# A change to a kernel

A Trainium2 kernel in raw Bass. Each change is traced through the code before it is run; then its result is given, and at the end why.

## The inputs

From the reference program:

~~~python
D_MODEL = 1024
BATCH = 1
SEQ = 256
DEPTH = 2
HEAD_DIM = 64
A_HEADS = 8
B_HEADS = 4
C_HEADS = 4
A_WIDTH = A_HEADS * HEAD_DIM
B_WIDTH = B_HEADS * HEAD_DIM
C_WIDTH = C_HEADS * HEAD_DIM
MIX_WIDTH = A_WIDTH + B_WIDTH + C_WIDTH
MOBA_BLOCK = 256
MOBA_TOPK = 3
MOBA_QCHUNK = 128
RET_CHUNK = 256
MLSTM_CHUNK = 128
PAD_MULT = 256
CONV_K = 4
RMS_EPS = 1e-6
HEAD_NORM_EPS = 1e-5
ROPE_BASE = 10000.0
SPLIT_SIZES = [A_WIDTH] * 4 + [B_WIDTH] * 4 + [C_WIDTH] * 5 + [C_HEADS, C_HEADS]
N_IN = sum(SPLIT_SIZES)
CTX_LEN = 256
GRID_W = 64
NA_HEADS = 6
NA_WIN_H = 8
NA_WIN_W = 16
NA_QBLK_W = 16
NA_KBLK_W = NA_QBLK_W + NA_WIN_W
SW_HEADS = 6
SW_KV_HEADS = 2
SW_WINDOW = 128
SW_BLOCK = 128
CONV_DIM = 256
CONV_WIDTH = 31
D_FF = 2816
EPS = 1e-6
NEG_INF = -1e30
N_BRANCH = 3
N_MOD = 9
A_DIM = NA_HEADS * HEAD_DIM
B_Q_DIM = SW_HEADS * HEAD_DIM
B_KV_DIM = SW_KV_HEADS * HEAD_DIM
IN_DIM = 3 * A_DIM + B_Q_DIM + 2 * B_KV_DIM + 2 * CONV_DIM + N_BRANCH * D_MODEL
def setup_inputs(seed=0):
    out = dict(first_inputs(seed))
    for name, value in second_inputs(seed + 1).items():
        if name != "x":
            out[name + "_2"] = value
    return out
def setup_inputs(seed=0):
    import zlib
    import numpy as np
    out = dict(_drawn_inputs(seed))
    spreads = {}
    factors = {'conv_b': 4.732,
     'ret_norm_w': 5.351,
     'mlstm_norm_w': 6.667,
     'b_gate_2': 8.0,
     'na_rpb_2': 8.0,
     'sw_sink_2': 8.0,
     'conv_dw_b_2': 6.837,
     'conv_ln_g_2': 3.577,
     'conv_ln_b_2': 8.0}
    for name, (base, spread) in spreads.items():
        noise = np.random.default_rng([zlib.crc32(name.encode()), seed]).standard_normal(out[name].shape)
        drawn = base * np.exp(spread * noise) if base else spread * noise
        out[name] = __import__('jax').numpy.asarray(drawn.astype(out[name].dtype))
    for name, factor in factors.items():
        out[name] = (out[name] * factor).astype(out[name].dtype)
    return out
~~~

## The kernel

This version passes the check below. Parts that the changes do not touch are left out, as marked.

~~~python
import concourse.bass as bass
from concourse import mybir
DEPTH = 2
D = 1024
NR = 5
NS = 3
HELD = 3
PARTS = {f: ((0, 8), (8, 6), (14, 8)) if f == 0 else ((0, 6), (6, 8), (14, 8)) for f in (0, 2, 3, 5)}
DENSE_BANKS = (0, 1, 2)
X_, C_ = 0, 1
NORMS = ((0, X_), (1, X_), (3, C_), (2, X_), (3, X_), (4, C_), (4, X_), (5, C_), (5, X_), (6, C_), (6, X_), (7, C_),
         (7, X_), (8, X_), (9, X_))
# ... lines 13 to 23 left out
        self.kind, self.l, self.i, self.bank, self.before, self.c0, self.n = kind, l, i, bank, before, c0, n
        self.halves = range(c0 // 256, (c0 + n + 255) // 256)
        self.cols = slice(c0, c0 + n)
def mix(**steps):
    out = []
    for name, n in steps.items():
        if name == "D":
            n *= 2
        out += [((2 * i + 1) / (2 * n), name) for i in range(n)]
    return [name for _, name in sorted(out, key=lambda x: x[0])]
def plan():
    U, S, T, order = [], [], [], []
    in_bank, ropes, att = {}, {}, {}
    turn = [0]
    def tile(kind, l, i, n, bank=None, c0=0):
        if bank is None:
            bank = DENSE_BANKS[turn[0] % len(DENSE_BANKS)]
            turn[0] += 1
        T.append(Tile(kind, l, i, bank, in_bank.get(bank), c0, n))
        in_bank[bank] = len(T) - 1
        return len(T) - 1
    def unit(src, mode, buf, stage, kb=0, first=True, last=True):
        U.append(Unit(src, mode, buf, stage, kb, first, last))
        return len(U) - 1
    def passes(units, halves):
        for c0, n in halves:
            for u, kind, l, i in units:
                S.append(Step(u, c0, n, [tile(kind, l, i, n, c0=c0)]))
    BOTH = ((256, 256), (0, 256))
    def feat(w, l, c0, nt, kind, buf, stage, n, i0=0, halves=None):
        us = [(unit((w, l, 0, 8, ((c0 + 128 * i, c0 + 128 * i + 128),)), "f", buf, stage), kind, l, i0 + i) for i in range(nt)]
        if halves:
            passes(us, halves)
        else:
            for u in us:
                passes([u], ((0, n),))
    def tokm(w, l, cols, kts, kind, buf, stage, nq, banks=None):
        ts = [tile(kind, l, q, sum(b - a for a, b in cols), banks and banks[q]) for q in range(nq)]
        k = 0
        for kt in kts:
            S.append(Step(unit((w, l, k, kt, cols), "t", buf, stage, k, k == 0, k + kt == 8), 0, nq, ts))
            k += kt
    def pairs(w, l, k0, kt, kind, buf, stage, kb, n, i0=0, nu=4):
        for i in range(i0, i0 + 2 * nu, 2):
            S.append(Step(unit((w, l, k0, kt, ((128 * i, 128 * i + 256),)), "f", buf, stage, kb), 0, n,
                          [tile(kind, l, i, n), tile(kind, l, i + 1, n)]))
    def hidden(f, l, name, j0, nj):
        us = []
        for j in range(j0, j0 + nj):
            us += [(f"w_ffn{name}_gu_2", 128 * j, "ga", j), (f"w_ffn{name}_gu_2", 2816 + 128 * j, "gb", j)]
        return [(unit((w, l, 0, 8, ((c, c + 128),)), "f", "H", 3 + f), kind, l, j) for w, c, kind, j in us]
    NORM = ["N"] * 10
    for l in range(DEPTH):
        order += ["0"] + (NORM if l else ["S", "S", "N", "H", "H"] + NORM[1:])
        feat("w_in", l, 3072, 4, "cp", "H1", l, 256)
        tokm("w_in", l, ((3584, 3840), (4352, 4360)), (3, 3, 2), "vcg", "H1", l, 2)
        order += mix(D=7, E=2) if l else mix(D=7)
        order += ["Q"] if l else ["K"]
        feat("w_in", l, 2048, 4, "pj", "H1", l, 256, 12)
        tokm("w_in", l, ((3840, 4096), (2560, 2816)), (2, 2, 2, 2), "cobv", "H1", l, 2)
        order += mix(D=8, M=8, E=1)
        feat("w_in", l, 2816, 2, "silu", "H1", l, 256, 16)
        order += mix(D=2, M=2, T=2)
# ... lines 87 to 123 stand in the diff
    order += mix(D=4) + ["1"]
    first = hidden(0, 0, "1", 2, PARTS[0][0][1] - 2)
    ctx(12)
    order += ["D", "D", "N"]
    order += ["D", "D", "N"]
    order += ["D", "N", "N", "D", "N", "N"] * 2
    order += ["D", "D", "N"]
    order += ["D", "D", "N"]
    order += ["D", "N", "D", "N"] + ["D", "N", "D", "N", "N"] * 2
    order += ["D"] * 6
    BORDER = ["("]
    BORDER += ["D", "V", "N", "D", "N", "V"]
    BORDER += ["D", "H", "N", "N", "D", "S", "N", "V"]
    BORDER += ["D", "H", "N", "N", "D", "N", "V"]
    BORDER += ["D", "N", "N", "S", "N", "H", "D", "N"]
    BORDER += ["D", "N", "N", "S", "D", "V", "N", "N"]
    BORDER += ["D", "N", "V", "D", "N", "N"]
    BORDER += ["D", "V", "N", "D"] + [")"] + ["D"] * 4
    def ffn(f, l, name, n, w, before, after):
        halves = BOTH if n == 512 else None
        alone = 2 * PARTS[0][0][1] if f == 0 else 0
        for h, (j0, nj) in enumerate(PARTS[f]):
            first = HELD if halves and h == 0 and f else 0
            us = hidden(f, l, name, j0, nj)
            if first:
                passes(us[:first], halves)
            for x in us[first:]:
                passes([x], ((0, 256 if alone and h == 0 else n),))
            held = HELD if halves and h == len(PARTS[f]) - 1 else 0
            us = [(unit((f"w_ffn{name}_down_2", l, j0, nj, ((128 * m, 128 * m + 128),)), "f", "G", (f, h)), f"dn{h}", l, m)
                  for m in range(8)]
            for x in us[:8 - held]:
                passes([x], ((0, n),))
            if held:
                passes(us[8 - held:], halves)
        nd = 44 + 24
        out = mix(D=alone, E=5) if alone else []
        nd -= before + after + alone
        return out + (mix(D=nd, E=w) if w else mix(D=nd))
    def mixer(l, last, norm):
        out = []
        nq = 256 if last else 512
        w = "w_in_2"
        def qa(tiles, halves):
            passes([(unit((w, l, 0, 8, ((128 * i, 128 * i + 128),)), "f", "H", norm), "qa", l, i) for i in tiles], halves)
# ... lines 169 to 180 left out
        out += mix(D=5 if last else 4) + ["K"]
# ... lines 182 to 186 left out
        feat(w, l, 1536, 1, "qb", "H", norm, 512, 3)
        for i in range(4):
            feat(w, l, 1792 + 128 * i, 1, "ua" if i < 2 else "ub", "H", norm, nq, i % 2)
            ropes[l, i] = T[tile("rope", l, i, 256)]
# ... lines 191 to 195 left out
        out += mix(D=nu, B=b0)
        for i in range(4):
            out += ["D", "D", "P"] + ["B"] * ((b1 * (i + 1)) // 4 - b1 * i // 4)
        out += mix(D=4, B=nb - b0 - b1, C=6)
# ... lines 200 to 210 left out
        out += ["F"] + mix(D=12, B=nb, C=17) + ["F"]
        out += mix(D=5, C=8)
        out += mix(D=7, L=3 * nq // 128)
        out += mix(D=8)
        if last:
            feat("w_out_2", l, 0, 8, "wo", "M", l, nq)
            return out + mix(D=8)
        feat("w_out_2", l, 0, 8 - HELD, "wo", "M", l, nq)
        us = [(unit(("w_out_2", l, 0, 8, ((128 * i, 128 * i + 128),)), "f", "M", l), "wo", l, i) for i in range(8 - HELD, 8)]
        passes(us, BOTH)
        return out + mix(D=8 - HELD)
    nw = 72 + 1 - 25
    B = ["D", "D"] * HELD
    order += ffn(0, 0, "1", 512, nw, 0, HELD) + B + BORDER
    order += mixer(0, False, 4) + B + BORDER
    order += ffn(2, 0, "2", 512, 73, HELD, HELD) + B + BORDER
    order += ffn(3, 1, "1", 512, 0, HELD, HELD) + B + BORDER
    order += mixer(1, True, 7) + NORM
    order += ffn(5, 1, "2", 256, 0, 0, 0) + NORM
    closed = {}
    for e, x in enumerate(S):
# ... lines 232 to 243 left out
    for name in order:
# ... lines 245 to 250 left out
        else:
            if name == "N":
# ... lines 253 to 266 left out
    order = out + ["V"] * (len(S) - n["V"])
    return U, S, T, order, ropes, att
# ... lines 269 to 271 left out
    def inc(self, *name):
        self.n += 1
        self.value[name] = self.n
        return self.sem, 1
    def same(self, *name):
        self.value[name] = self.n
    def at(self, *name):
        if not self.sealed:
            return self.sem, 0
        return self.sem, self.value[name]
# ... lines 282 to 284 left out
    def wait_ge(self, sem, value):
        if value > self.had.get(sem.name, 0):
            self.e.wait_ge(sem, value)
            self.had[sem.name] = value
class Counting:
    def then_inc(self, *a):
        return self
# ... lines 292 to 294 left out
    scalar_tensor_tensor = tensor_reduce = reciprocal = bn_stats = bn_aggr = memset = dma_start = op
def program(nc, t, out):
# ... lines 297 to 301 left out
    U, S, T, order, ROPE, ATT = plan()
# ... lines 303 to 315 left out
    MR = sb("MR", [128, 2, 16])
# ... lines 317 to 320 left out
    def at(name, off, shape, d=f32):
        return nc.alloc_sbuf_tensor_at(name, shape, d, offset=R0 + int(off * K))
# ... lines 323 to 334 left out
    AR = at("AR", 114, [128, 2, 1024])
# ... lines 336 to 348 left out
    HN = at("HN", 48.25, [128, 2, 80])
    JK1 = at("JK1", 49, [128, 1024], mybir.dt.bfloat16)
    NT1 = at("NT1", 42.5, [128, 4, 256])
    PJB = at("PJB", 52, [128, 12, 256])
# ... lines 353 to 357 left out
    P1 = at("P1", 99, [128, 2, 384])
# ... lines 359 to 362 left out
    ST1 = at("ST1", 104.5, [128, 256])
# ... lines 364 to 366 left out
    QB = at("QB", 56, [128, 4, 512])
# ... lines 368 to 371 left out
    CV = at("CV", 108.5, [128, 2, 512])
# ... lines 373 to 384 left out
    PS = [nc.alloc_psum_tensor(f"PS{i}", [128, 512], f32) for i in range(8)]
# ... lines 386 to 393 left out
    pa, aa, va = (signal(f"att1_{e}") for e in ("pe", "act", "dve"))
# ... lines 395 to 413 left out
    def heads(x, w):
        return x.rearrange("p (h d) -> p h d", d=w)
# ... lines 416 to 427 left out
    LAST1 = max(u for u in range(NU) if U[u].buf == "H1")
    def pj(i):
        return PJA[:, i, :] if i < 12 else PJB[:, i - 12, :]
    ROWS1 = (slice(0, 128), slice(128, 384))
# ... lines 432 to 435 left out
    def tensor_program(e):
# ... lines 437 to 439 left out
        def released(d):
            if d is None:
                return
            kind = T[d].kind
            if kind == "att":
                q.wait_ge(*va.at("yt", T[d].l, T[d].i))
                return
            if kind == "rope":
                q.wait_ge(*vp.at("rt", T[d].l, T[d].i))
                return
            if kind in ("vcg", "cp", "cobv", "pj", "va", "qa", "v2", "qb", "ua", "ub", "gt0", "gt1", "gt2"):
                q.wait_ge(*ad.at("ev", d))
            if kind not in ("cp", "cobv", "pj", "va", "qa", "v2", "qb", "ua", "ub", "gt0", "gt1", "gt2"):
                q.wait_ge(*vd.at("ev", d))
        def operand(un, k, halves):
            l, kk = un.stage, un.kb + k
            if un.buf == "H1":
# ... lines 457 to 466 left out
            if un.buf == "Y1":
                if kk < 4:
                    q.wait_ge(*va.at("y", l, kk))
# ... lines 470 to 483 left out
        def dense():
            for x in S:
# ... lines 486 to 489 left out
                for y, (j, k) in enumerate(todo):
# ... lines 491 to 493 left out
                    if k == 0 and un.first:
                        released(T[d].before)
# ... lines 496 to 498 left out
                    P = PS[T[d].bank]
                    a, z = un.first and k == 0, un.last and k == un.kt - 1
                    c = slice(128 * j, 128 * j + 128)
                    if un.mode == "f":
                        xh, xl = operand(un, k, T[d].halves)
                        m = T[d].cols
# ... lines 505 to 622 left out
        def retention():
            PO = PS[7]
            for l in range(DEPTH):
# ... lines 626 to 632 left out
                for h in range(5):
# ... lines 634 to 641 left out
                    if h > 0:
# ... lines 643 to 647 left out
                        S = PR[:, g % 2, :]
# ... lines 649 to 653 left out
                for _ in range(6):
                    yield
                for i in range(2):
                    P = PS[4 + i]
                    q.wait_ge(*vr.at("hn", l))
                    for x in range(2):
                        c = 256 * x + 128 * i
                        y = e.transpose(P[:, 128 * x:128 * x + 128], YT[:, c:c + 128], IDN)
                    y.then_inc(*pr.inc("y", l, i))
                    yield
        def attention1():
            for l in range(DEPTH):
                for i in range(6):
                    j = i - 2
                    if j >= 0:
                        d = ATT[l, j]
                        released(d.before)
                        P = PS[d.bank]
                        for y in range(2):
                            q.wait_ge(*ad.at("va", l, y))
                            for a in range(2):
                                q.wait_ge(*aa.at("pt", l, j, a))
                                c = 128 * j + 64 * a
                                z = mm(P[64 * a:64 * a + 64, 128 * y:256], VA[:, y, c:c + 64],
                                       PT1[:, a, 0:256] if y == 0 else PT1[:, a, 256:384], y == 0, y == 1)
                        z.then_inc(*pa.inc("v", l, j))
                    if i < 4:
                        if i:
                            q.wait_ge(*aa.at("exp", l, i - 1, 1, 1))
                        else:
                            q.wait_ge(*vr.at("yt", l, 1))
                        q.wait_ge(*ad.at("pj", l, i))
                        q.wait_ge(*ad.at("pj", l, 4 + i))
                        for x in range(2):
                            for a in range(2):
                                z = mm(PS[4 + 3 * a][:, ROWS1[x]], half(PJA, a)[:, i, 128 * x:128 * x + 128],
                                       half(PJA, a)[:, 4 + i, 0:128 * (x + 1)])
                        z.then_inc(*pa.inc("s", l, i))
                    j = i - 1
                    if 0 <= j < 4:
                        for a in range(2):
                            q.wait_ge(*va.at("n", l, j, a))
                            if j:
                                q.wait_ge(*aa.at("pt", l, j - 1, a))
                            for y in range(3):
# ... lines 699 to 704 stand in the diff
                n = len(jobs)
                for br in range(2):
                    for i in range(n + 2):
                        if i < n:
                            p, x = jobs[i]
                            if i or br:
                                q.wait_ge(*ab.at("exp", l, *((br, i - 1, 1) if i else (0, n - 1, 1))))
                            else:
                                q.wait_ge(*vn.at("h", 4 + 3 * l, 7, 0))
                            if br == 0:
                                Q_, K_ = QA[:, p, :], QA[:, 3 + p, :]
                                q.wait_ge(*ad.at("qa", l, p))
                                q.wait_ge(*ad.at("qa", l, 3 + p))
                            else:
                                Q_, K_ = QB[:, p, :], QB[:, 3, :]
                                q.wait_ge(*vp.at("ro", l, p))
                                q.wait_ge(*vp.at("ro", l, 3))
                            k0, kt = keys2(x)
                            for a in range(2):
                                z = mm(PS[4 + a][:, 0:128 * kt], half(Q_, a)[:, 128 * x:128 * x + 128],
                                       half(K_, a)[:, 128 * k0:128 * (k0 + kt)])
                            z.then_inc(*pb.inc("s", l, br, i))
                        j = i - 1
                        if 0 <= j < n:
                            for a in range(2):
                                q.wait_ge(*vb.at("n", l, br, j, a))
                                if j or br:
                                    q.wait_ge(*ab.at("pt", l, *((br, j - 1, a) if j else (0, n - 1, a))))
                                for y in range(keys2(jobs[j][1])[1]):
                                    z = e.transpose(PS[6 + a][:, 128 * y:128 * y + 128],
                                                    P2[:, 2 * (j % 2) + a, 128 * y:128 * y + 128], IDN)
                                z.then_inc(*pb.inc("t", l, br, j, a))
                        j = i - 2
                        if 0 <= j < n and jobs[j][1] % 2:
                            p, x = jobs[j]
                            k0, kt = keys2(x)
                            if j > 1 or br:
                                q.wait_ge(*vb.at("y", l, *((br, j - 2) if j > 1 else (0, n - 1))))
                            else:
                                q.wait_ge(*ad.at("v2", l, 3))
                            for y in range(kt):
                                q.wait_ge(*ad.at("v2", l, k0 + y))
                                for a in range(2):
                                    q.wait_ge(*ab.at("pt", l, br, j, a))
                                    c = 128 * p + 64 * a if br == 0 else 384 + 64 * a
# ... lines 750 to 762 left out
        def lnorm():
            for l in range(DEPTH):
                nt = 2 if l == DEPTH - 1 else 4
                for x in range(nt):
                    P = PS[4]
                    q.wait_ge(*ab.at("exp", l, 1, 3 * nt - 1, 1))
# ... lines 769 to 785 left out
        return dict(D=dense(), N=norm(), M=mlstm(), T=retention(), A=attention1(), B=attention2(), P=rope(), L=lnorm())
    def scalar_program(e):
# ... lines 788 to 810 left out
        def evictions():
            silu = [0]
            for e_ in S:
                un = U[e_.u]
                for d in e_.tiles if un.last else ():
                    x = T[d]
# ... lines 817 to 821 left out
                    elif x.kind == "vcg":
                        q.wait_ge(*pd.at("t", d))
                        af(VC[:, i, :, 0:64], heads(P[:, 0:256], 64), ACT.Copy).then_inc(*ad.inc("ev", d))
# ... lines 825 to 834 left out
                    elif x.kind == "silu":
                        s = silu[0]
                        silu[0] += 1
                        q.wait_ge(*pd.at("t", d))
                        if s >= 2:
                            q.wait_ge(*vd.at("silu", s - 2))
                        af(TM1[:, s % 2, 0:n], P[:, 0:n], ACT.Tanh, scale=0.5).then_inc(*ad.inc("tanh", d))
                    elif x.kind == "va":
                        q.wait_ge(*pd.at("t", d))
                        af(VA[:, i, :], P[:, :], ACT.Copy).then_inc(*ad.inc("ev", d))
                        ad.same("va", l, i)
# ... lines 846 to 964 left out
                    yield
                    yield
                    if c == 0:
                        q.wait_ge(*vm.at("ws0", l))
                        af(WS, WS, ACT.Exp).then_inc(*am.inc("ws", l))
                        yield
                        yield
                    else:
                        yield
                    yield
                for _ in range(5):
                    yield
                for i in range(2):
                    q.wait_ge(*vm.at("yt", l, i))
                    af(YH1[:, 6 + i, :], TM1[:, i, 256:512], ACT.Copy).then_inc(*am.inc("yh", l, i))
                    yield
        def retention():
            for l in range(DEPTH):
                for _ in range(15):
                    yield
                for i in range(2):
                    q.wait_ge(*vr.at("yt", l, i))
                    af(YH1[:, 4 + i, :], RT[:, :], ACT.Copy).then_inc(*ar.inc("yh", l, i))
                    yield
        def attention1():
            for l in range(DEPTH):
                for i in range(6):
                    j = i - 2
                    if j >= 0:
                        q.wait_ge(*va.at("yt", l, j))
                        af(YH1[:, j, :], RT[:, :], ACT.Copy).then_inc(*aa.inc("yh", l, j))
                    j = i - 1
                    if 0 <= j < 4:
                        for a in range(2):
                            q.wait_ge(*pa.at("t", l, j, a))
                            if j:
                                q.wait_ge(*pa.at("v", l, j - 1))
                            af(PT1[:, a, :], PS[5 + a][:, 0:384], ACT.Copy).then_inc(*aa.inc("pt", l, j, a))
                    if i < 4:
                        for a in range(2):
                            for x in range(2):
                                g = 4 * i + 2 * a + x
                                q.wait_ge(*va.at("m", l, i, a, 1))
                                if i:
# ... lines 1009 to 1014 stand in the diff
                jobs = jobs2(l)
                n = len(jobs)
                for br in range(2):
                    for i in range(n + 2):
                        j = i - 1
                        if 0 <= j < n:
                            x = jobs[j][1]
                            kt = keys2(x)[1]
                            c = slice(128 * (x % 2), 128 * (x % 2) + 128)
                            for a in range(2):
                                q.wait_ge(*pb.at("t", l, br, j, a))
                                if x % 2 == 0 and (j or br):
                                    q.wait_ge(*pb.at("v", l, *((br, j - 1) if j else (0, n - 1))))
                                af(PT2[:, a, 0:kt, c], heads(PS[6 + a][:, 0:128 * kt], 128), ACT.Copy).then_inc(
                                    *ab.inc("pt", l, br, j, a))
                        if i < n:
                            p, x = jobs[i]
                            nk = 128 * keys2(x)[1]
                            for a in range(2):
                                g = 2 * (n * br + i) + a
                                q.wait_ge(*vb.at("m", l, br, i, a))
                                if i >= 2 or br:
                                    q.wait_ge(*pb.at("t", l, *((br, i - 2, a) if i >= 2 else (0, n - 2 + i, a))))
                                af(P2[:, 2 * (i % 2) + a, 0:nk], PS[4 + a][:, 0:nk], ACT.Exp, bias=ST2[:, g:g + 1],
                                   acc=ST2[:, 64 + g:65 + g]).then_inc(*ab.inc("exp", l, br, i, a))
                                if br:
                                    y = 192 + 2 * i + a
                                    af(ST2[:, y:y + 1], vec("sink", 6 * l + p + 3 * a), ACT.Exp, bias=ST2[:, g:g + 1]).then_inc(
                                        *ab.inc("sink", l, i, a))
                        j = i - 2
                        if 0 <= j < n and jobs[j][1] % 2:
                            p, x = jobs[j]
                            q.wait_ge(*pb.at("v", l, br, j))
                            c = slice(128 * (x - 1), 128 * (x + 1))
                            af(YH2[:, 3 * br + p, c], PS[3][:, 0:256], ACT.Copy).then_inc(*ab.inc("yh", l, br, j))
                        yield
        def lnorm():
            for l in range(DEPTH):
                nt = 2 if l == DEPTH - 1 else 4
                for x in range(nt):
                    yield
                    yield
                    for i in range(2):
                        V = LT[:, 1, 256 + 128 * i:384 + 128 * i]
# ... lines 1059 to 1070 left out
        return dict(H=casts(), Q=ctx(), N=norm(), M=mlstm(), T=retention(), A=attention1(), B=attention2(), L=lnorm(), E=ada(), V=evictions())
    def vector_program(e):
# ... lines 1073 to 1075 left out
        def ts(o, a, s1, s2, op0, op1):
            if op1 is None:
                return e.tensor_scalar(o, a, s1, None, op0)
            return e.tensor_scalar(o, a, s1, s2, op0, op1)
# ... lines 1080 to 1098 left out
        def evictions():
            silu = [0]
            for e_ in S:
                un = U[e_.u]
                for d in e_.tiles if un.last else ():
                    x = T[d]
# ... lines 1105 to 1109 left out
                    elif x.kind == "cobv":
                        q.wait_ge(*ad.at("co", l, i))
                        ts(CO[:, i, :], CO[:, i, :], 0.5, 0.5, ALU.mult, ALU.add).then_inc(*vd.inc("co", l, i))
                    elif x.kind == "silu":
                        s = silu[0]
                        silu[0] += 1
                        q.wait_ge(*ad.at("tanh", d))
                        stt(pj(i), TM1[:, s % 2, 0:n], 1.0, P[:, 0:n], ALU.add, ALU.mult).then_inc(*vd.inc("ev", d))
                        vd.same("silu", s)
                        vd.same("pj", l, i)
                    elif x.kind == "o1":
# ... lines 1121 to 1159 left out
                    elif x.kind == "ub":
                        V = UT[:, 2, 0:n]
                        q.wait_ge(*ad.at("ub", l, i))
                        ts(V, V, 0.5, 0.5, ALU.mult, ALU.add).then_inc(*vd.inc("us", l, i))
# ... lines 1164 to 1182 left out
                if un.last and T[e_.tiles[0]].kind == "ob2":
                    for d in e_.tiles:
                        l, i, n = T[d].l, T[d].i, T[d].n
# ... lines 1186 to 1189 left out
        def norm():
            for j, s in NORMS:
                P, o = PS[norm_bank(j, s)], 2 * s
                q.wait_ge(*pn.at("ms", j, s))
                ts(SM[:, o:o + 2], P[:, 0:2], 1.0 / D, 1e-6, ALU.mult, ALU.add).then_inc(*vn.inc("v", j, s))
# ... lines 1195 to 1199 left out
                for i in range(2):
                    x = ts(DG[:, o + i, :], IDN, SM[:, 8 + o + i:9 + o + i], None, ALU.mult, None)
# ... lines 1202 to 1239 left out
        def head_norm(x, sig, l, src, dst, ready):
            S, A, V, R = HN[:, x, 0:48], HN[:, x, 48:64], HN[:, x, 64:72], HN[:, x, 72:80]
# ... lines 1242 to 1247 left out
            for g in range(8):
                q.wait_ge(*sig.at("bs", l, 7))
                y = e.bn_aggr(A[:, 2 * g:2 * g + 2], S[:, 6 * g:6 * g + 6])
# ... lines 1251 to 1255 left out
            ts(V, HN[:, x, 49:64:2], 1e-5, None, ALU.add, None).then_inc(*sig.inc("var", l))
            yield
            q.wait_ge(*(gm if x else gr).at("pow", l))
            for g in range(8):
                y = ts(dst(g), src(g), A[:, 2 * g:2 * g + 1], R[:, g:g + 1], ALU.subtract, ALU.mult)
            y.then_inc(*sig.inc("hn", l))
            yield
        def mlstm():
            P = PS[3]
            for l in range(DEPTH):
                for i in range(4):
                    A = PJB[:, 8 + i, :]
                    if i == 0:
                        ts(SM[:, 36:52], vec("conv_w", 16 * l, 16), 0.5, None, ALU.mult, None).then_inc(*vm.inc("hw", l))
                        ts(SM[:, 52:56], vec("conv_b", 4 * l, 4), 0.5, None, ALU.mult, None).then_inc(*vm.inc("hb", l))
                        ts(SM[:, 34:36], vec("mlstm_norm_w", 2 * l, 2), 0.5, None, ALU.mult, None).then_inc(*vm.inc("nw", l))
                        q.wait_ge(*vm.at("hb", l))
                    q.wait_ge(*ad.at("cp", l, i))
                    ts(A, CP[:, i, 0:256], SM[:, 36 + i:37 + i], SM[:, 52 + i:53 + i], ALU.mult, ALU.add).then_inc(
                        *vm.inc("c", l, i, 0))
                    for j in range(1, 4):
                        q.wait_ge(*vm.at("c", l, i, j - 1))
                        stt(A, CP[:, i, j:j + 256], SM[:, 36 + 4 * j + i:37 + 4 * j + i], A, ALU.mult, ALU.add).then_inc(
                            *vm.inc("c", l, i, j))
                    q.wait_ge(*am.at("t", l, i))
                    stt(A, CP[:, i, 3:259], 1.0, A, ALU.add, ALU.mult).then_inc(*vm.inc("q", l, i))
# ... lines 1282 to 1294 left out
                for c in range(2):
# ... lines 1296 to 1298 left out
                    for h in range(4):
                        y = ts(MI[:, 0, 128 * h:128 * h + 128], IDN, RR[:, c, h:h + 1], None, ALU.mult, None)
# ... lines 1301 to 1310 left out
                    rmax(MX, heads(M1, 128), False).then_inc(*vm.inc("mx", l, c))
                    yield
                    if c == 0:
                        rmax(RHO, heads(P[:, :], 128), False).then_inc(*vm.inc("rho0", l))
                        q.wait_ge(*vm.at("rho0", l))
                        ts(RHO, RHO, 0.0, None, ALU.max, None).then_inc(*vm.inc("rho", l))
                        q.wait_ge(*vm.at("rho", l))
                        tt(MS, BL, RHO, ALU.add).then_inc(*vm.inc("ms", l))
                        ts(UU[:, c, :], MX, 0.0, None, ALU.max, None).then_inc(*vm.inc("u", l, c))
# ... lines 1320 to 1323 left out
                    ts(NU_[:, c, :], UU[:, c, :], -1.0, None, ALU.mult, None).then_inc(*vm.inc("nu", l, c))
# ... lines 1325 to 1341 left out
                    if c == 0:
# ... lines 1343 to 1345 left out
                        for h in range(4):
                            y = ts(KT[:, 64 * h:64 * h + 64], P[:, 64 * h:64 * h + 64], WS[:, h:h + 1], 0.125, ALU.mult, ALU.mult)
# ... lines 1348 to 1369 left out
                    e.reciprocal(DN[:, c, :], DN[:, c, :]).then_inc(*vm.inc("dn", l, c))
# ... lines 1371 to 1379 left out
                for i in range(2):
                    V = TM1[:, i, 256:512]
                    q.wait_ge(*pm.at("y", l, i))
                    q.wait_ge(*vd.at("pj", l, 18 + i))
                    q.wait_ge(*vm.at("nw", l))
                    stt(V, PJB[:, 6 + i, :], SM[:, 34 + i:35 + i], P[:, 0:256], ALU.mult, ALU.mult).then_inc(*vm.inc("yt", l, i))
                    q.wait_ge(*am.at("yh", l, i))
                    tt(YL1[:, 6 + i, :], V, YH1[:, 6 + i, :].bitcast(f32), ALU.subtract).then_inc(*vm.inc("y", l, i))
                    yield
        def retention():
            PO = PS[7]
            for l in range(DEPTH):
                q.wait_ge(d_one, 48)
                ts(SM[:, 32:34], vec("ret_norm_w", 2 * l, 2), 0.5, None, ALU.mult, None).then_inc(*vr.inc("nw", l))
                for i in range(4):
                    P, A = PS[4 + i % 2], PJB[:, i, :]
                    q.wait_ge(*pr.at("ro", l, i))
                    if i:
                        q.wait_ge(*vr.at("ro", l, i - 1))
                    tt(RT[:, :], P[:, 0:256], CS1[:, 1, :], ALU.mult).then_inc(*vr.inc("rt", l, i))
                    tt(A, A, CS1[:, 0, :], ALU.mult).then_inc(*vr.inc("rc", l, i))
                    q.wait_ge(*vr.at("rc", l, i))
                    tt(A, A, RT[:, :], ALU.add).then_inc(*vr.inc("ro", l, i))
                    yield
                for h in range(5):
                    if h < 4:
                        q.wait_ge(*pr.at("sc", l, h))
                        if h >= 2:
                            q.wait_ge(*pr.at("pw", l, h - 2))
                        tt(PR[:, h % 2, :], PS[4 + h % 2][:, 0:384], DT[:, h, :], ALU.mult).then_inc(*vr.inc("sc", l, h))
                    yield
                yield from head_norm(0, vr, l, lambda g: PO[:, 64 * g:64 * g + 64], lambda g: YT[:, 64 * g:64 * g + 64],
                                     pr.at("pw", l, 3))
                yield
                for i in range(2):
                    q.wait_ge(*pr.at("y", l, i))
                    q.wait_ge(*vd.at("pj", l, 16 + i))
                    q.wait_ge(*vr.at("nw", l))
                    if i:
                        q.wait_ge(*vr.at("y", l, 0))
                    stt(RT[:, :], PJB[:, 4 + i, :], SM[:, 32 + i:33 + i], PS[4 + i][:, 0:256], ALU.mult, ALU.mult).then_inc(
                        *vr.inc("yt", l, i))
                    q.wait_ge(*ar.at("yh", l, i))
                    tt(YL1[:, 4 + i, :], RT[:, :], YH1[:, 4 + i, :].bitcast(f32), ALU.subtract).then_inc(*vr.inc("y", l, i))
                    yield
# ... lines 1425 to 1441 stand in the diff
                        q.wait_ge(*vd.at("pj", l, 8 + o))
                        if o:
                            q.wait_ge(*va.at("y", l, o - 1))
                        else:
                            q.wait_ge(*vr.at("y", l, 1))
                        stt(RT[:, :], PJA[:, 8 + o, :], 0.5, PS[ATT[l, o].bank][:, 0:256], ALU.mult, ALU.mult).then_inc(
                            *va.inc("yt", l, o))
                    if i < 4:
                        q.wait_ge(*pa.at("s", l, i))
                        for a in range(2):
                            P = PS[4 + 3 * a][:, 0:384]
                            stt(P, ALI[:, :], 2.0 ** -(2 * i + a + 1), P, ALU.mult, ALU.add).then_inc(*va.inc("b", l, i, a))
                        for a in range(2):
                            q.wait_ge(*va.at("b", l, i, a))
                            for x in range(2):
                                g = 4 * i + 2 * a + x
                                rmax(ST1[:, g:g + 1], PS[4 + 3 * a][:, ROWS1[x]], True).then_inc(*va.inc("m", l, i, a, x))
# ... lines 1459 to 1464 stand in the diff
                jobs = jobs2(l)
                n = len(jobs)
                for br in range(2):
                    for i in range(n + 2):
                        j = i - 1
                        if 0 <= j < n:
                            g = 2 * (n * br + j)
                            Z, Y = ST2[:, 64 + g:66 + g], ST2[:, 128 + g:130 + g]
                            if br:
                                q.wait_ge(*ab.at("sink", l, j, 1))
                                tt(Z, Z, ST2[:, 192 + 2 * j:194 + 2 * j], ALU.add).then_inc(*vb.inc("z", l, j))
                                q.wait_ge(*vb.at("z", l, j))
                            else:
                                q.wait_ge(*ab.at("exp", l, br, j, 1))
                            e.reciprocal(Y, Z).then_inc(*vb.inc("r", l, br, j))
                            q.wait_ge(*vb.at("r", l, br, j))
                            nk = 128 * keys2(jobs[j][1])[1]
                            for a in range(2):
                                P = P2[:, 2 * (j % 2) + a, 0:nk]
                                ts(P, P, Y[:, a:a + 1], None, ALU.mult, None).then_inc(*vb.inc("n", l, br, j, a))
                        if i < n:
                            p, x = jobs[i]
                            nk = 128 * keys2(x)[1]
                            q.wait_ge(*pb.at("s", l, br, i))
                            for a in range(2):
                                P = PS[4 + a]
                                if x < 2 and br == 0:
                                    q.wait_ge(*vk.at("bm", l))
                                    tt(P[:, 0:256], P[:, 0:256], BM[:, x, 2 * p + a, :], ALU.add).then_inc(*vb.inc("b", l, br, i, a))
                                elif x < 2:
                                    c = slice(128, 256) if x == 0 else slice(0, 128)
                                    tt(P[:, c], P[:, c], CAU if x == 0 else CAT, ALU.add).then_inc(*vb.inc("b", l, br, i, a))
                            for a in range(2):
                                P, g = PS[4 + a], 2 * (n * br + i) + a
                                M = ST2[:, g:g + 1]
                                if x < 2:
                                    q.wait_ge(*vb.at("b", l, br, i, a))
                                rmax(M, P[:, 0:nk], True).then_inc(*vb.inc("m" if br == 0 else "m0", l, br, i, a))
                            for a in range(2 if br else 0):
                                g, h = 2 * (n * br + i) + a, p + 3 * a
                                M = ST2[:, g:g + 1]
                                q.wait_ge(*vb.at("m0", l, br, i, a))
                                ts(M, M, SM[:, 56 + h:57 + h], None, ALU.min, None).then_inc(*vb.inc("m", l, br, i, a))
                        j = i - 2
                        if 0 <= j < n and jobs[j][1] % 2:
# ... lines 1510 to 1515 left out
        def rope():
            for l in range(DEPTH):
                q.wait_ge(d_cs2, 16)
                for i in range(4):
                    A, V = QB[:, i, 0:256], RT2[:, :]
# ... lines 1521 to 1524 left out
                    tt(A, A, CS2[:, 0, :], ALU.mult).then_inc(*vp.inc("rc", l, i))
                    q.wait_ge(*vp.at("rc", l, i))
                    tt(A, A, V, ALU.add).then_inc(*vp.inc("ro", l, i))
                    yield
        def conv():
            for l in range(DEPTH):
                n = 256 if l == DEPTH - 1 else 512
                for j in range(31):
                    for i in range(2):
                        A = CV[:, i, 0:n].rearrange("p (s n) -> p s n", n=256)
                        x = HP[:, i, 0:n // 256, j:j + 256]
                        w = vec("dw_w", 62 * l + 2 * j + i)
                        if j == 0:
                            q.wait_ge(*vd.at("hp", l, i))
                            ts(A, x, w, vec("dw_b", 2 * l + i), ALU.mult, ALU.add).then_inc(*vc.inc("c", l, j, i))
                        else:
                            q.wait_ge(*vc.at("c", l, j - 1, i))
                            stt(A, x, w, A, ALU.mult, ALU.add).then_inc(*vc.inc("c", l, j, i))
                    yield
        def lnorm():
            S6, MV = ST2[:, 240:246], ST2[:, 246:248]
            for l in range(DEPTH):
                nt = 2 if l == DEPTH - 1 else 4
                for x in range(nt):
# ... lines 1549 to 1554 left out
                    ts(SM[:, 16:17], MV[:, 1:2], 1e-6, None, ALU.add, None).then_inc(*vl.inc("var", l, x))
# ... lines 1556 to 1561 left out
                    ts(LT[:, 0, 256 * (x % 2):256 * (x % 2) + 256], P[:, 0:256], MV[:, 0:1], SM[:, 24:25], ALU.subtract, ALU.mult).then_inc(
# ... lines 1563 to 1566 left out
                    for i in range(2):
# ... lines 1568 to 1570 left out
                        ts(u, P[:, 128 * i:128 * i + 128], vec("ln_g", 2 * l + i), vec("ln_b", 2 * l + i), ALU.mult,
# ... lines 1572 to 1581 left out
        def ada():
            for l in range(DEPTH):
# ... lines 1584 to 1586 left out
                for i in range(9):
                    both = l == 0 or i < 5
                    M = MR[:, i % 2, :]
                    for k in range(8):
# ... lines 1591 to 1596 left out
                        A = AR[:, y % 2, :]
                        if x:
                            q.wait_ge(*vw.at("w", l, x - 1))
                        if both:
                            stt((JK1 if l == 0 and x < 19 else JK)[:, :], A, 0.5, CB[:, 1, :], ALU.mult, ALU.mult, M[:, 2 * k + 1:2 * k + 2])
                        stt(A, A, 0.5, CB[:, 0, :], ALU.mult, ALU.mult, M[:, 2 * k:2 * k + 1]).then_inc(*vw.inc("w", l, x))
                        if k == 7:
                            q.wait_ge(*vw.at("w", l, x))
                            for s in range(2 if both else 1):
                                z = tt(MOD[:, l, i, :, s], M[:, s:16:2], vec("b_ada", 72 * l + 8 * i, 8), ALU.add)
                            z.then_inc(*vw.inc("sum", l, i))
                            q.wait_ge(*vw.at("sum", l, i))
                            if i in (2, 5, 8):
                                for s in range(2 if both else 1):
                                    z = ts(MOD[:, l, i, :, s], MOD[:, l, i, :, s], 1.0 if i == 5 else 0.5, None, ALU.mult, None)
# ... lines 1612 to 1620 left out
        def misc():
            yield
            for l in range(DEPTH):
                n = 256 if l == DEPTH - 1 else 512
                e.memset(HP[:, :, :, :], 0.0).then_inc(*vk.inc("hp0", l))
                ts(ST2[:, 216:240], vec("b_gate", 24 * l, 24), 0.5, None, ALU.mult, None).then_inc(*vk.inc("hb", l))
                ts(SM[:, 56:62], vec("sink", 6 * l, 6), -1.0, None, ALU.mult, None)
# ... lines 1628 to 1634 left out
        return dict(S=splits(), N=norm(), M=mlstm(), T=retention(), A=attention1(), B=attention2(), P=rope(), C=conv(),
                    L=lnorm(), E=ada(), K=misc(), V=evictions())
    def pool_program(e):
# ... lines 1638 to 1650 left out
        def evictions():
            for e_ in S:
                un = U[e_.u]
                for d in e_.tiles if un.last else ():
                    x = T[d]
# ... lines 1656 to 1750 left out
        return dict(V=evictions(), Q=ctx(), N=norm(), M=mlstm(), T=retention(), L=lnorm(), E=ada(), K=misc())
# ... lines 1752 to 1768 left out
    def steps(streams):
        for name in order:
# ... lines 1771 to 1796 left out
_WEIGHTS = ["w_in", "w_out", "w_ffn1_gu_2", "w_ffn1_down_2", "w_ffn2_gu_2", "w_ffn2_down_2", "w_in_2",
            "w_out_a_2", "w_out_b_2", "w_out_c_2", "w_out_2"]
def constants():
# ... lines 1800 to 1814 left out
    cst = np.concatenate([ident, tri, rot, cau, cau.T, np.where(inw, 3e38, -1e30).astype(f)], axis=1)
# ... lines 1816 to 1820 left out
    for h in range(4):
        d = (np.arange(256)[None, :] - i[:, None]).astype(f)
        full = np.where(d >= 0, np.exp((lg[h] * np.maximum(d, f(0.0))).astype(f)), f(0.0)).astype(f) * f(0.125)
# ... lines 1824 to 1827 left out
    ang = (pos[:, None] * th[None, :]).astype(f).T
# ... lines 1829 to 1831 left out
    a2 = np.concatenate([(tk // 64).astype(f)[:, None] * inv, (tk % 64).astype(f)[:, None] * inv], axis=1).astype(f).T
# ... lines 1833 to 1835 left out
def kernel(**inputs):
# ... lines 1837 to 1857 left out
    for u, un in enumerate(units):
# ... lines 1859 to 1862 left out
    arrays = {"vec": _np.ascontiguousarray(_np.concatenate([p for _, p in parts], axis=1)),
              "xT": _np.ascontiguousarray(a["x"][0].T), "ctxT": _np.ascontiguousarray(a["ctx_2"][0].T),
# ... lines 1865 to 1874 left out
    return _np.ascontiguousarray(r.results[0]["out_0_dram"].T)[None]
~~~

## The check

Each version is built for the chip and then run in the instruction-level simulator with its race detector on. The run must end, and the outputs must be finite and agree with the reference within bounds. A version can fail by a data race, a semaphore race, a deadlock, NaN or inf, wrong values, a read of memory that it has not written, or a refusal by the build. The simulator fills memory that was never written with NaN and refuses most reads of bytes that still belong to an earlier tile. The race detector takes semaphore waits and drains, with what follows from them, as order. Queue order serves between TensorE's matmuls and transposes, except in the row-tile case below; on another engine it does not order a compute instruction's write after an earlier compute instruction's read, whatever the distance. It also counts as data races, when nothing orders them, two engines on one PSUM bank and 32-partition quadrant, reads included; two matmuls from different row tiles of one tiling mode into one bank and quadrant; and two Pool instructions in which different Q7 cores both read or both write the same 16 partitions, the cores being counted from each operand's start partition. A wait on an engine's compute instruction covers its earlier compute instructions. Most reads of SBUF or PSUM bytes last written under another tensor's name are refused, padding included.

## Change 1, to the kernel above

~~~diff
--- before.py
+++ after.py
@@ -87,37 +87,31 @@
         feat("w_in", l, 0, 8, "pj", "H1", l, 256, 0)
         tokm("w_in", l, ((1024, 1536),), (2, 2, 2, 2), "va", "H1", l, 2)
         order += mix(D=12, M=14, T=15, E=7 if l else 6)
-        def heads(i, n):
-            for j in range(i, i + n):
-                if j >= 2:
-                    att[l, j - 2] = T[tile("att", l, j - 2, 256)]
-            return ["A"] * n
-        feat("w_in", l, 1536, 2, "silu", "H1", l, 256, 8)
-        order += mix(D=2, M=2) + heads(0, 1)
-        feat("w_in", l, 1792, 2, "silu", "H1", l, 256, 10)
-        order += mix(D=2, M=2) + heads(1, 1)
-        feat("w_in", l, 4096, 2, "silu", "H1", l, 256, 18)
-        order += mix(D=2, M=2) + ["M", "M"] + heads(2, 1)
+        def heads(i):
+            if i >= 2:
+                att[l, i - 2] = T[tile("att", l, i - 2, 256)]
+            return ["A"]
+        for i, c in enumerate((1536, 1664, 1792, 1920, 4096, 4224)):
+            feat("w_in", l, c, 1, "silu", "H1", l, 256, 8 + i if i < 4 else 14 + i)
+            order += mix(D=1, M=1) + (["M", "M"] if i == 5 else []) + (["A"] if i % 2 else heads(i // 2))
         if l == 0:
-            pairs("w_out", l, 4, 4, "o1", "Y1", l, 4, 256, 0, 2)
-            order += mix(D=1) + heads(3, 1) + mix(D=1)
-            order += heads(4, 1)
-            pairs("w_out", l, 4, 4, "o1", "Y1", l, 4, 256, 4, 2)
-            order += mix(D=2, E=1) + heads(5, 1)
+            for i in range(4):
+                pairs("w_out", l, 4, 4, "o1", "Y1", l, 4, 256, 2 * i, 1)
+                order += mix(D=1, E=i // 3) + (heads(3), ["A"], heads(4) + ["A"], heads(5) + ["A"])[i]
             pairs("w_out", l, 0, 4, "o0", "Y1", l, 0, 256)
             order += mix(D=4, E=2)
     def ctx(n):
         passes([first.pop(0) for _ in range(n)], BOTH[:1])
     order += ["N"]
     pairs("w_out", 1, 4, 4, "o1", "Y1", 1, 4, 256, 0, 1)
-    order += ["D", "D", "N"]
+    order += ["D", "D", "N"] + heads(3)
     pairs("w_out", 1, 4, 4, "o1", "Y1", 1, 4, 256, 2, 1)
-    order += ["D", "N", "N", "D", "N", "N"] + heads(3, 1)
+    order += ["D", "N", "N", "D", "N", "N", "A"]
     pairs("w_out", 1, 4, 4, "o1", "Y1", 1, 4, 256, 4, 2)
-    order += ["D", "N", "N", "D", "N", "N", "D", "D"] + heads(4, 1)
+    order += ["D", "N", "N", "D", "N", "N"] + heads(4) + ["A", "D", "D"]
     first = hidden(0, 0, "1", 0, 2)
     ctx(2)
-    order += ["D"] * 4 + heads(5, 1)
+    order += ["D"] * 4 + heads(5) + ["A"]
     ctx(2)
     order += ["D"] * 4
     pairs("w_out", 1, 0, 4, "o0", "Y1", 1, 0, 256)
@@ -699,6 +693,7 @@
                                 z = e.transpose(PS[5 + a][:, 128 * y:128 * y + 128], P1[:, a, 128 * y:128 * y + 128], IDN)
                             z.then_inc(*pa.inc("t", l, j, a))
                     yield
+                    yield
         def attention2():
             for l in range(DEPTH):
                 jobs = jobs2(l)
@@ -1009,6 +1004,7 @@
                                     q.wait_ge(*pa.at("t", l, i - 1, a))
                                 af(P1[:, a, ROWS1[x]], PS[4 + 3 * a][:, ROWS1[x]], ACT.Exp, bias=ST1[:, g:g + 1],
                                    acc=ST1[:, 64 + g:65 + g]).then_inc(*aa.inc("exp", l, i, a, x))
+                    yield
                     yield
         def attention2():
             for l in range(DEPTH):
@@ -1425,17 +1421,6 @@
         def attention1():
             for l in range(DEPTH):
                 for i in range(6):
-                    j = i - 1
-                    if 0 <= j < 4:
-                        Z, Y = ST1[:, 64 + 4 * j:68 + 4 * j], ST1[:, 128 + 4 * j:132 + 4 * j]
-                        q.wait_ge(*aa.at("exp", l, j, 1, 1))
-                        e.reciprocal(Y, Z).then_inc(*va.inc("r", l, j))
-                        q.wait_ge(*va.at("r", l, j))
-                        for a in range(2):
-                            for x in range(2):
-                                P = P1[:, a, ROWS1[x]]
-                                z = ts(P, P, Y[:, 2 * a + x:2 * a + x + 1], None, ALU.mult, None)
-                            z.then_inc(*va.inc("n", l, j, a))
                     o = i - 2
                     if o >= 0:
                         q.wait_ge(*pa.at("v", l, o))
@@ -1459,6 +1444,18 @@
                     if o >= 0:
                         q.wait_ge(*aa.at("yh", l, o))
                         tt(YL1[:, o, :], RT[:, :], YH1[:, o, :].bitcast(f32), ALU.subtract).then_inc(*va.inc("y", l, o))
+                    yield
+                    j = i
+                    if 0 <= j < 4:
+                        Z, Y = ST1[:, 64 + 4 * j:68 + 4 * j], ST1[:, 128 + 4 * j:132 + 4 * j]
+                        q.wait_ge(*aa.at("exp", l, j, 1, 1))
+                        e.reciprocal(Y, Z).then_inc(*va.inc("r", l, j))
+                        q.wait_ge(*va.at("r", l, j))
+                        for a in range(2):
+                            for x in range(2):
+                                P = P1[:, a, ROWS1[x]]
+                                z = ts(P, P, Y[:, 2 * a + x:2 * a + x + 1], None, ALU.mult, None)
+                            z.then_inc(*va.inc("n", l, j, a))
                     yield
         def attention2():
             for l in range(DEPTH):
~~~

### Trace

1. Hunks in order.
- Plan, both layers: `heads(i, n)` becomes `heads(i)`, which makes one "att" tile when `i >= 2` and returns `["A"]`. The three two-tile silu feats become six one-tile feats, with one "A" after each.
- Plan, `l == 0`: two `pairs(..., nu=2)` calls become a loop of four `pairs(..., nu=1)`, with the "A" slots picked from a tuple by `[i]`. This touches dense banks 0, 1, 2, `turn`, `in_bank`, `T` and `att`.
- Plan, layer 1 tail: "A" slots are split in two, and `heads(3..5)` is called outside a loop.
- TensorE and ScalarE `attention1`: one more `yield` per trip.
- VectorE `attention1`: the reciprocal and normalisation of P1 move from the start of trip j+1 to a second half of trip j, after a new `yield`. Semaphores are "r" and "n"; buffers are ST1 and P1.

2. "A" slot count against yields. Each engine's generator now yields 6 × 2 = 12 times per layer. The silu loop gives: trip 0 `heads(0)`, 1 "A", 2 `heads(1)`, 3 "A", 4 `heads(2)`, 5 "A", so 6 slots. The layer 0 loop takes 1, 1, 2, 2 = 6, making 12. In the layer 1 tail: `heads(3)`, "A", `heads(4) + ["A"]`, `heads(5) + ["A"]` = 6, making 12. The counts agree. "E" also agrees: `i // 3` is 0, 0, 0, 1, one in all as before, and `mix(E=0)` adds nothing.

3. Silu columns and indices. Columns 1536, 1664, 1792, 1920 get indices 8 to 11; 4096 and 4224 get 14 + 4 = 18 and 14 + 5 = 19. These are the old tiles 8..11 and 18..19. M slots: six plus the two extra, as before. Nothing is lost.

4. Does moving the normalisation break P1? In trip j the block waits `aa.at("exp", l, j, 1, 1)`. ScalarE issues that exp in its trip j, first half, after `va "m"`, which VectorE issued in its own first half. The wait names an increment that needs nothing later from VectorE. TensorE's transposes for j are in trip j+1 and wait `va.at("n", l, j, a)`. The next exp into P1 waits `pa.at("t", l, i - 1, a)`. Chain: exp(j), n(j), t(j), exp(j+1). The waits "exp" and "r" travel with the block. Closed; no new operand kind appears.

5. Are the "att" tiles each made once? `heads` has a side effect: `att[l, i - 2] = T[tile("att", l, i - 2, 256)]`, and `tile` advances `turn[0]`, appends to `T` and rewrites `in_bank`. The layer 0 loop evaluates
`(heads(3), ["A"], heads(4) + ["A"], heads(5) + ["A"])[i]`.
Python builds the whole tuple before indexing it, so all three `heads` calls run in each of the four trips. That makes 12 "att" tiles for heads 1, 2, 3 instead of 3, and `att[0, 1..3]` end as those of the last trip. `heads(2)` in the silu loop stands in a conditional expression and is called only when `i == 4`, so ATT[0, 0] is single.

6. Bank run by hand. Let the turn before the loop be at relative bank r0 (banks r0, r1, r2 a rotation of 0, 1, 2). Each trip takes 2 tiles for `pairs` and 3 for the tuple.
- Trip 0: o1 0 in r0, o1 1 in r1, att 1 in r2, att 2 in r0, att 3 in r1.
- Trip 1: o1 2 in r2, o1 3 in r0, att 1 in r1, att 2 in r2, att 3 in r0.
- Trip 2: o1 4 in r1, o1 5 in r2, att 1 in r0, att 2 in r1, att 3 in r2.
- Trip 3: o1 6 in r0, o1 7 in r1, att 1 in r2, att 2 in r0, att 3 in r1.
So ATT[0, 1] is trip 3's tile in r2, and its `before` is the last tile recorded in r2: trip 2's att 3, with `kind == "att"`, l = 0, i = 3.

7. Does that `before` matter? TensorE, trip i = 3, j = 1:
`d = ATT[l, j]`, then `released(d.before)`. For kind "att", `released` does `q.wait_ge(*va.at("yt", T[d].l, T[d].i))`, which is `va.at("yt", 0, 3)`. That increment comes from VectorE in trip 5 (o = 3): `q.wait_ge(*pa.at("v", l, o))` with o = 3, then the `stt` with `then_inc(*va.inc("yt", l, o))`. `pa "v", 0, 3` comes from TensorE in its trip 5, j = 3, behind the blocked trip 3 in the same queue. VectorE also needs "v", 0, 1 in trip 3 before it can come to trip 5.

8. Could the wait drop out or be met otherwise? `wait_ge` is skipped only if `value > self.had` is false. The value of `va "yt", 0, 3` is higher than that of anything TensorE waited for on that semaphore earlier: `inc` counts up in program order, and "yt" 3 follows "yt" 0, 1 and 2. The semaphore is counted by VectorE attention alone, so no other increment reaches it. `at` takes the value from the `value` table once sealed, so a later-issued name is found and not refused. The Trainium skill says that engines have their own instruction streams and meet only through semaphores, and that MATMULs start and complete in program order; nothing can bring head 3's matmul ahead of this wait.

9. Does the blocked "A" come before anything that could relieve it? In loop trip 0 the order is D, then `heads(3)`'s "A", whose first half is TensorE's trip 3. The two o1 tiles before it have ordinary predecessors or att 0. TensorE stops at head 1's `mm`. Later steps have the same fault: o1 3 in r0 waits for trip 0's att 2, that is `yt`, 0, 2, in a D slot before the "A" of head 2. It is met later than the first.

10. Layer 1 tail: `heads(3)`, `heads(4)`, `heads(5)` are plain list expressions, each run once, so ATT[1, 1..3] are single and ordered with the dense tiles. No fault there. The lines of `plan` that follow `closed = {}` are partly left out; the printed ones walk `S` and `order`, and the "att" tiles are in neither list, so their `before` links stand as made.

11. Weighing. The moved normalisation and the halved slots close. The tuple makes each layer 0 "att" tile four times, and head 1's product waits for the output of head 3, which stands behind it on TensorE and depends on it through VectorE. The cycle is there on every schedule, before any output is formed. Reused banks with wrong release tiles could also have given races or wrong values, but execution does not come that far. The forecast is a deadlock.

Verdict before the run: it deadlocks (chance of passing: 3 in 100).

### Result

The version deadlocked.

~~~text
DeadlockException: Deadlock detected!
simulate(): machine quiescent with 29 timeline(s) still parked — deadlock:
  core 0 I-10662: parked on SemWait { wait: SyncWait { sync_type: semaphore, id: 118, ant_name: Some("s_att1_dve"), wait_mode: sem_ge_imm, wait_value: Some(43), wait_reg: None }, receive_overhead_ns: 12 }
  core 0 I-1378: parked on SemWait { wait: SyncWait { sync_type: semaphore, id: 118, ant_name: Some("s_att1_dve"), wait_mode: sem_ge_imm, wait_value: Some(30), wait_reg: None }, receive_overhead_ns: 8 }
  core 0 I-200: parked on SemWait { wait: SyncWait { sync_type: semaphore, id: 102, ant_name: Some("s_dense_dve"), wait_mode: sem_ge_imm, wait_value: Some(53), wait_reg: None }, receive_overhead_ns: 0 }
  core 0 I-4678: parked on SemWait { wait: SyncWait { sync_type: semaphore, id: 116, ant_name: Some("s_att1_pe"), wait_mode: sem_ge_imm, wait_value: Some(9), wait_reg: None }, receive_overhead_ns: 7 }
[cut]
~~~

## Trying a fix

Steps 5 to 7 found it. On `s_att1_dve`, 43 is `"yt", 0, 3`, likely TensorE's wait, and 30 is `"yt", 0, 1`; `s_att1_pe` 9 is `"v", 0, 1`. The cut message closes that cycle. Only the chosen `heads` call may run; layer 1 already does so.

~~~diff
--- before.py
+++ after.py
@@ -98,5 +98,5 @@
             for i in range(4):
                 pairs("w_out", l, 4, 4, "o1", "Y1", l, 4, 256, 2 * i, 1)
-                order += mix(D=1, E=i // 3) + (heads(3), ["A"], heads(4) + ["A"], heads(5) + ["A"])[i]
+                order += mix(D=1, E=i // 3) + (["A"] if i == 1 else heads((3, 0, 4, 5)[i]) + ["A"] * (i // 2))
             pairs("w_out", l, 0, 4, "o0", "Y1", l, 0, 256)
             order += mix(D=4, E=2)
~~~

The conditional calls `heads` with 3, 4 and 5 once each and keeps slot counts 1, 1, 2, 2. Head 1's tile then follows silu 19 in its bank, head 2's follows o1 3, and head 3's follows head 2's, so each release comes from earlier work. The remaining risk is the left-out placement of "V" slots, or a race in the halved trips that the deadlock hid; the printed chains exp, n, t and pt close. Chance of passing: 88 in 100.

The patched version passed the check.

The run confirms that the cycle is gone once each head's tile is made once; the patched version was not run on a chip. In the printed code only TensorE and ScalarE wait for `"yt", 0, 3`, and ScalarE's wait stands behind its own wait for 30, so the wait for 43 is TensorE's. The patch cures the fault: it changes the program's waits, adds no order and gives up nothing of the change. Building the tuple once before the loop would not do: each `heads` call takes the next bank, so the order of the tiles matters. The moved normalisation and halved slots passed together, not each alone.

## Why change 1 failed

The rule comes from the code: a release must not wait on work queued behind it on the same engine. Before the change each `heads` call was a statement part evaluated once per head, so no head's tile could name a later head's as its `before`. A chip would hang as well, since the cyclic waits are in the program; not run.

The trace in hindsight. The forecast was right. Step 5 decided it, by seeing that the tuple is built in full on every trip; steps 6 and 7 turned that into the wait on head 3. The result settles the doubt of step 8, whether the wait might drop out: it stands. Step 11 says too much where it has each layer 0 "att" tile made four times: that holds for heads 1 to 3, while head 0's is made once, as step 5 says.

Step 9's second fault, o1 3 waiting on head 2, comes from the same tuple and is absent from the patched version, where head 2's tile is first made in trip 2. Step 10 noted left-out lines of `plan`; the risk that the try named in the placement of "V" slots did not show in the run.

To carry over. When calls that allocate tiles or advance a bank turn are moved into a tuple that is then indexed, or into a loop, count how often each call runs and re-derive the tile whose release each one waits for.
